# A change to a kernel

A Trainium2 kernel in Tile. Each change is traced through the code before it is run; then its result is given, and at the end why.

## The inputs

From the reference program:

~~~python
D_MODEL = 1024
BATCH = 1
SEQ = 256
DEPTH = 2
GRID_W = 64
CTX_LEN = 256
N_EVEN = (DEPTH + 1) // 2
N_ODD = DEPTH // 2
MIX_WIDTH = D_MODEL
DA_HEADS = 4
DA_DK = 64
DA_DV = 2 * DA_DK
MLA_HEADS = 4
MLA_NOPE = 128
MLA_ROPE = 64
MLA_V = 128
MLA_Q_LORA = 256
MLA_KV_LORA = 128
EV_IN = 3 * DA_HEADS * 2 * DA_DK + MLA_Q_LORA + MLA_KV_LORA + MLA_ROPE
NA_HEADS = 16
NA_DH = 64
NA_KH = 8
NA_KW = 16
D_FF = -(-8 * D_MODEL // (3 * 256)) * 256
ROPE_THETA = 10000.0
Q_BLOCK = 128
EPS = 1e-6
NEG_INF = -1e30
CHUNK = 64
PE_DIM = 256
M_HEADS = 4
M_DK = 256
M_DV = 256
M_QK = M_HEADS * M_DK
M_V = M_HEADS * M_DV
CONV_K = 4
R_HEADS = 4
R_DK = 256
R_DV = 512
R_QK = R_HEADS * R_DK
R_V = R_HEADS * R_DV
ROPE_BASE = 10000.0
D_FF_2 = 4 * D_MODEL
IN_SIZES = (M_QK, M_QK, M_V, M_V, M_HEADS, M_HEADS, R_QK, R_QK, R_V, R_V, D_MODEL, D_MODEL)
N_IN = M_QK * 2 + M_V * 2 + M_HEADS * 2 + R_QK * 2 + R_V * 2 + D_MODEL * 2
F_GATE_OFFSET = M_QK * 2 + M_V * 2 + M_HEADS
def setup_inputs(seed=0):
    out = dict(first_inputs(seed))
    for name, value in second_inputs(seed + 1).items():
        if name != "x":
            out[name + "_2"] = value
    return out
def setup_inputs(seed=0):
    import zlib
    import numpy as np
    out = dict(_drawn_inputs(seed))
    spreads = {}
    factors = {'da_q_g': 5.784,
     'da_k_g': 5.042,
     'da_lq1': 200.0,
     'da_lk1': 3.212,
     'da_lq2': 3.305,
     'mla_q_a_g': 8.0,
     'mla_kv_a_g': 5.48,
     'mla_q_g': 8.0,
     'mla_k_g': 8.0,
     'mla_kr_g': 8.0,
     'na_q_g': 8.0,
     'na_k_g': 8.0,
     'na_rpb': 5.832,
     'conv_b_2': 8.0,
     'm_norm_g_2': 3.234,
     'r_norm_g_2': 3.182,
     'b_ff2_2': 3.392,
     'norm3_g_2': 21.02,
     'b_ff1_2': 3.148}
    for name, (base, spread) in spreads.items():
        noise = np.random.default_rng([zlib.crc32(name.encode()), seed]).standard_normal(out[name].shape)
        drawn = base * np.exp(spread * noise) if base else spread * noise
        out[name] = __import__('jax').numpy.asarray(drawn.astype(out[name].dtype))
    for name, factor in factors.items():
        out[name] = (out[name] * factor).astype(out[name].dtype)
    return out
~~~

## The kernel

This version passes the check below. Parts that the changes do not touch are left out, as marked.

~~~python
import math
import numpy as np
import concourse.bacc as bacc
import concourse.bass as bass
import concourse.tile as tile
from concourse import mybir
from concourse.bass_utils import run_bass_kernel_spmd
F32 = mybir.dt.float32
FR = mybir.dt.float32r
AF = mybir.ActivationFunctionType
OP = mybir.AluOpType
X = mybir.AxisListType.X
PSUM = bass.MemoryType.PSUM
P = 128
D = 1024
EPS = 1e-6
# ... lines 17 to 22 stand in the diff
WIN_AT = {"mq": 0, "mk": 1024, "mv": 2048, "mo": 3072, "rq": 4104, "rk": 5128, "rv": 6152, "rg": 8200, "gm": 10248, "gr": 11272}
COLS = (
    ("mod_b0", 48), ("mod_b1", 48), ("mix_g0", 8), ("mix_g1", 8), ("ffn_g0", 8), ("ffn_g1", 8),
    ("q_a_g", 2), ("kv_a_g", 1), ("mq_g", 1), ("mk_g", 1), ("da_o_g", 1), ("na_q_g", 1), ("na_k_g", 1),
    ("n1g0", 8), ("n1g1", 8), ("n2g0", 8), ("n2g1", 8), ("n3g0", 8), ("n3g1", 8),
    ("b_mq0", 8), ("b_mk0", 8), ("b_rq0", 8), ("b_rk0", 8), ("b_mq1", 8), ("b_mk1", 8), ("b_rq1", 8), ("b_rk1", 8),
    ("cw0", 64), ("cw1", 64), ("cb0", 16), ("cb1", 16), ("mng0", 8), ("mng1", 8), ("rng0", 16), ("rng1", 16),
    ("bf0", 32), ("bf1", 32),
# ... lines 31 to 35 left out
def offsets(spec):
    at, out = 0, {}
    for n, w in spec:
        out[n] = (at, w)
        at += w
    return out, at
COL_AT, NCOL = offsets(COLS)
ROW_AT, NROW = offsets(ROWS)
class Act:
    def __init__(self, net, kt, ntok):
        self.wide = ntok == 512
        n = (kt + 3) // 4
        self.h = [net.slot([P, 4, 512], FR) for _ in range(n)]
        self.l = [net.slot([P, 4, 512], FR) for _ in range(n)] if self.wide else self.h
# ... lines 50 to 64 left out
        return self.h[k // 4][:, k % 4, :self.ntok]
    def mlo(self, k):
        o = 0 if self.wide else 256
        return self.l[k // 4][:, k % 4, o:o + self.ntok]
class Net:
    def __init__(self, tc, a, dbg=None):
        self.tc, self.nc, self.a = tc, tc.nc, a
# ... lines 72 to 77 stand in the diff
        return f"{s}{self.n}"
    def slot(self, shape, dt=F32):
        return self.slots.tile(shape, dt, name=self.uid("a"), tag="a")
    def s2(self, shape=(P, 512), dt=F32):
        return self.scr.tile(list(shape), dt, name=self.uid("s"), tag="s")
    def tiny(self, n, dt=F32):
        return self.tin.tile([P, n], dt, name=self.uid("t"), tag="t" if n <= 16 else f"t{n}")
    def mm(self):
        return self.ps.tile([P, 512], F32, name=self.uid("m"), tag="mm", bufs=4)
    def at(self):
        return self.ps.tile([P, 512], F32, name=self.uid("q"), tag="at", bufs=3)
    def ob(self):
        return self.ps.tile([P, 512], F32, name=self.uid("o"), tag="o", bufs=1)
    def col(self, name, k=None):
        o, w = COL_AT[name]
        return self.pcol[:, o:o + w] if k is None else self.pcol[:, o + k:o + k + 1]
# ... lines 94 to 96 left out
    def chunk(self, src, k0, nk, n):
        nc = self.nc
        raw = self.wp.tile([P, nk, n], F32, name=self.uid("wr"), tag="wr", bufs=4)
        nc.sync.dma_start(raw, src[:, k0:k0 + nk, :])
        hi = self.wp.tile([P, nk, n], FR, name=self.uid("wh"), tag="wh", bufs=5)
        lo = self.wp.tile([P, nk, n], FR, name=self.uid("wl"), tag="wl", bufs=5)
        nc.scalar.copy(hi, raw)
        self.turn += 1
        e = nc.gpsimd if self.turn % self.pool_share == 0 else nc.vector
        e.tensor_tensor(lo, raw, hi.bitcast(F32), op=OP.subtract)
        return hi, lo
    def mm3(self, out, ah, al, bh, bl, first, last):
        nc = self.nc
        nc.tensor.matmul(out, ah, bh, start=first, stop=False)
        nc.tensor.matmul(out, ah, bl, start=False, stop=False)
        nc.tensor.matmul(out, al, bh, start=False, stop=last)
    def gemm(self, src, kt, n, toks, evac, order="k", first=0):
        chunks = [(k, min(2, kt - k)) for k in range(0, kt, 2)]
        chunks = chunks[first // 2:] + chunks[:first // 2]
        outs = [None] * len(toks)
        ws = []
        def run(i, c):
            act, ta, t = toks[i]
            if c == 0:
                outs[i] = self.mm()
            o = outs[i][:, :n]
            (k0, nk), (wh, wl) = chunks[c], ws[c]
            end = c == len(chunks) - 1
            for j in range(nk):
                self.mm3(o, act.hi(k0 + j, ta), act.lo(k0 + j, ta), wh[:, j, :], wl[:, j, :], c == 0 and j == 0, end and j == nk - 1)
            if end:
                evac(t, o)
        if order == "t":
            ws += [self.chunk(src, k0, nk, n) for k0, nk in chunks]
# ... lines 131 to 133 left out
        else:
            for c, (k0, nk) in enumerate(chunks):
                ws.append(self.chunk(src, k0, nk, n))
                for i in range(len(toks)):
                    run(i, c)
    def gemm_t(self, src, kt, act, fs, evac):
        n = act.ntok
        per = 512 // n
        outs = [self.mm() for _ in range(4 // per)]
        for k0 in range(0, kt, 2):
            nk = min(2, kt - k0)
            wh, wl = self.chunk(src, k0, nk, 512)
            for i, f in enumerate(fs):
                o = outs[i // per][:, i % per * n:(i % per + 1) * n]
                c = slice(f * P, (f + 1) * P)
                for j in range(nk):
                    k = k0 + j
                    self.mm3(o, wh[:, j, c], wl[:, j, c], act.mhi(k), act.mlo(k), k == 0 and i % per == 0, k == kt - 1 and i % per == per - 1)
                if k0 + nk == kt and i % per == per - 1:
                    o = outs[i // per]
                    evac(i // per, o if per == 1 else o.rearrange("p (f t) -> p f t", f=2))
    def transpose(self, srcs):
        o = self.at()
        for j, s in enumerate(srcs):
            self.nc.tensor.transpose(o[:, j * P:(j + 1) * P], s, self.ident)
        return o
    def split(self, o, n, act, k, t, scale=None, gains=None):
        nc = self.nc
        src = o[:, :n * P].rearrange("p (j t) -> p j t", t=P)
        h, l = act.hin(k, n, t), act.lon(k, n, t)
        if gains is not None:
            y = self.s2((P, n, P))
            nc.vector.tensor_tensor(y, src, gains[:, :, None].to_broadcast([P, n, P]), op=OP.mult)
            src = y
        if scale is None:
            nc.scalar.copy(h, src)
            self.turn3 = getattr(self, "turn3", 0) + 1
            e = nc.gpsimd if gains is not None and self.turn3 % 2 else nc.vector
            e.tensor_tensor(l, src, h.bitcast(F32), op=OP.subtract)
        else:
            nc.scalar.activation(h, src, AF.Copy, scale=scale)
            nc.vector.scalar_tensor_tensor(l, src, scale, h.bitcast(F32), op0=OP.mult, op1=OP.subtract)
    def rsqrt(self, var, n):
        r = self.tiny(n)
        self.nc.gpsimd.tensor_tensor(r, var, self.mhalf[:, :n], op=OP.pow)
        return r
    def rstd(self, x):
        nc = self.nc
        ss = self.tiny(2)
# ... lines 183 to 188 left out
    def normed(self, x, act, t, a, b=None):
        nc = self.nc
        r = self.rstd(x)
        for j in range(2):
# ... lines 193 to 199 left out
            for i in range(4):
# ... lines 201 to 204 left out
                else:
                    nc.scalar.activation(y[:, c], o[:, c], AF.Identity, scale=a[:, k:k + 1], bias=b[:, k:k + 1])
            y = y.rearrange("p (j t) -> p j t", t=P)
            h = act.hin(4 * j, 4, t)
            nc.scalar.copy(h, y)
            nc.vector.tensor_tensor(act.lon(4 * j, 4, t), y, h.bitcast(F32), op=OP.subtract)
    def raw(self, o):
        r = self.s2()[:, :o.shape[1]]
        self.nc.scalar.copy(r, o)
        return r
    def head_rms(self, o, g, d):
        nc = self.nc
        sq = self.s2()
        nc.scalar.activation(sq[:, :g * d], o, AF.Square)
        ss = self.tiny(g)
        nc.vector.tensor_reduce(ss, sq[:, :g * d].rearrange("p (g d) -> p g d", d=d), axis=X, op=OP.add)
        m = self.tiny(g)
        nc.vector.tensor_scalar(m, ss, 1.0 / d, EPS, op0=OP.mult, op1=OP.add)
        return self.rsqrt(m, g)
    def scaled(self, o, r, g, d):
        y = self.s2()
        self.nc.vector.tensor_tensor(y[:, :g * d].rearrange("p (g d) -> p g d", d=d), o.rearrange("p (g d) -> p g d", d=d),
                                     r[:, :, None].to_broadcast([P, g, d]), op=OP.mult)
        return y
    def rope(self, q, tab, t, g, gain):
# ... lines 230 to 244 left out
        nc.vector.tensor_tensor(yv, yv, zv, op=OP.add)
        return y
    def softmax(self, o, n, scale, sums):
        nc = self.nc
        mx = self.tiny(1)
        nc.vector.tensor_reduce(mx, o[:, :n], axis=X, op=OP.max)
        nm = self.tiny(1)
        self.last = nc.vector.tensor_scalar(nm, mx, -scale, None, op0=OP.mult)
        e = self.s2()
        nc.scalar.activation(e[:, :n], o[:, :n], AF.Exp, scale=scale, bias=nm, accum_out=sums)
        return e
    def pv(self, out, e, n, vs):
        nc = self.nc
        nk = n // P
        o = self.transpose([e[:, i * P:(i + 1) * P] for i in range(nk)])
        pt = self.s2()
        self.turn2 = getattr(self, "turn2", 0) + 1
        if self.turn2 % 2:
            nc.scalar.copy(pt[:, :n], o[:, :n])
        else:
            nc.vector.tensor_copy(pt[:, :n], o[:, :n])
        for i in range(nk):
            nc.tensor.matmul(out, pt[:, i * P:(i + 1) * P], vs[i], start=(i == 0), stop=(i == nk - 1))
    def gates(self, l, idx, conds):
        nc = self.nc
        gt = self.slot([P, 2, D])
        for c in range(conds):
            for j in range(2):
                o = self.at()
# ... lines 274 to 277 left out
                nc.scalar.copy(gt[:, c, j * 512:(j + 1) * 512], o)
        return gt
    def modulation(self, l, k0, k1, conds, pool=(), early=False):
        nc = self.nc
        m, acc = self.mod[l], self.macc
        box = {}
        def step(k):
            if early:
                if k % 2 == 0:
                    box[0] = self.slot([P, 2, D])
                    nc.sync.dma_start(box[0], self.a["mod_w"][l, k:k + 2].rearrange("k p d -> p k d"))
                w = box[0][:, k % 2, :]
            else:
                w = self.kp.tile([P, D], F32, name=self.uid("mw"), tag="mw", bufs=2)
                nc.sync.dma_start(w, self.a["mod_w"][l, k])
            for c in range(conds):
                for j in range(2):
                    s = slice(j * 512, (j + 1) * 512)
                    out = w[:, s] if c == conds - 1 else self.kp.tile([P, 512], F32, name=self.uid("mj"), tag="mj", bufs=2)
# ... lines 297 to 305 stand in the diff
                    nc.vector.tensor_tensor(m[:, c, k0:k1], acc[:, l, 0, c, k0:k1], acc[:, l, 1, c, k0:k1], op=OP.add)
# ... lines 307 to 315 stand in the diff
        self.nc.vector.scalar_tensor_tensor(a, m[:, c, shift * 8 + 8:shift * 8 + 16], 1.0, g, op0=OP.add, op1=OP.mult)
        return a, m[:, c, shift * 8:shift * 8 + 8]
    def add_gated(self, xt, gate):
        def evac(nb):
            def f(t, o):
                x, c = xt(t)
                s = slice(nb * 512, (nb + 1) * 512)
                tmp = self.s2()
                self.nc.vector.tensor_tensor(tmp, o, gate[:, c, s], op=OP.mult)
                self.nc.gpsimd.tensor_tensor(x[:, s], x[:, s], tmp, op=OP.add)
            return f
        return evac
    def run(self):
        tc, nc, a = self.tc, self.nc, self.a
        with tc.tile_pool(name="k", bufs=1) as self.keep, tc.tile_pool(name="w", bufs=1) as self.wp, \
                tc.tile_pool(name="a", bufs=12) as self.slots, tc.tile_pool(name="s", bufs=14) as self.scr, \
                tc.tile_pool(name="t", bufs=24) as self.tin, tc.tile_pool(name="ps", bufs=1, space=PSUM) as self.ps:
            with tc.tile_pool(name="k1", bufs=1) as self.kp:
                self.constants()
                self.first()
            with tc.tile_pool(name="k2", bufs=1, reuse_waits="tile") as self.kp:
                self.second()
    def const(self, name, shape):
        t = (self.keep if name in ("pcol", "ident", "gb") else self.kp).tile(shape, F32, name=name, tag=name)
        self.nc.sync.dma_start(t, self.a[name])
        return t
    def constants(self):
# ... lines 343 to 349 left out
        self.macc = self.kp.tile([P, 2, 2, 2, 48], F32, name="macc")
        self.mod = [self.kp.tile([P, 2, 48], F32, name=f"mod{l}") for l in range(2)]
        self.pcol = self.const("pcol", [P, NCOL])
        for f in self.modulation(0, 0, 16, 2, {(k, 1) for k in range(16) if k % 3}, early=True):
            f()
        self.side = self.modulation(0, 16, 40, 2, {(k, 1) for k in range(16, 40)})
# ... lines 356 to 367 left out
    def first(self):
# ... lines 369 to 371 left out
        for n in ("da_q", "da_k", "ml_q", "ml_k"):
            c = self.kp.tile([P, 2, 64], F32, name="c" + n)
            s = self.kp.tile([P, 2, 64], F32, name="s" + n)
# ... lines 375 to 377 left out
        lam = self.lam()
        aff = [self.affine(0, 0, self.col("mix_g0"), c) for c in range(2)]
        h = Act(self, 8, 512)
        for t in TOK:
            x, c = self.token(t)
            self.normed(x, h, t, *aff[c])
        y = self.even(h, tabs, lam)
# ... lines 385 to 390 stand in the diff
            self.gemm(a["w_out"][0, nb], 8, 512, [(y, t, t) for t in TOK], ev(nb), first=4)
        self.dbg("x_mix0", self.x)
        self.dbg("c_mix0", self.ctx)
        aff = [self.affine(0, 3, self.col("ffn_g0"), c) for c in range(2)]
        h = Act(self, 8, 512)
        for t in TOK:
            x, c = self.token(t)
            self.normed(x, h, t, *aff[c])
        self.side = self.modulation(0, 40, 48, 2) + self.modulation(1, 0, 16, 2) + self.modulation(1, 16, 48, 1)
        self.swiglu(0, h, TOK, [4, 4, 3], 2)
# ... lines 401 to 406 stand in the diff
            x, c = self.token(t)
            self.normed(x, hx if t < 2 else hc, t % 2, *aff[c])
        y = self.odd(hx, hc)
        gate = self.gates(1, 2, 1)
        ev = self.add_gated(self.token, gate)
        for nb in range(2):
            self.gemm(a["w_out"][1, nb], 8, 512, [(y, t, t) for t in range(2)], ev(nb), first=4)
        self.dbg("x_mix1", self.x)
        aff = self.affine(1, 3, self.col("ffn_g1"), 0)
# ... lines 416 to 420 left out
    def lam(self):
        nc = self.nc
        s = self.tiny(2)
        for i, (q, k) in enumerate((("lq1", "lk1"), ("lq2", "lk2"))):
            junk = self.s2()
            nc.vector.scalar_tensor_tensor(junk[:, :64], self.row(q), 1.0, self.row(k), op0=OP.mult, op1=OP.mult,
                                           accum_out=s[:, i:i + 1])
        e = self.tiny(2)
        nc.scalar.activation(e, s, AF.Exp)
        lam = self.kp.tile([P, 1], F32, name="lam")
        nc.vector.scalar_tensor_tensor(lam, e[:, 0:1], 0.8 - 0.6 * math.exp(-0.3 * 0), e[:, 1:2], op0=OP.add, op1=OP.subtract)
        return lam
    def even(self, h, tabs, lam):
        nc, a = self.nc, self.a
        toks = [(h, t, t) for t in TOK]
        dqT, dkT = self.slot([P, 4, 512]), self.slot([P, 4, 512])
        dv = self.slot([P, 4, 512])
        def qk(dst, name):
            def f(t, o):
                o = self.raw(o)
                q = self.scaled(o, self.head_rms(o, 8, 64), 8, 64)
                y = self.rope(q.rearrange("p (g d) -> p g d", d=64), tabs[name], t, 8, self.row(name))
                o2 = self.transpose([y[:, i * P:(i + 1) * P] for i in range(4)])
                nc.scalar.copy(dst[:, :, t * P:(t + 1) * P], o2.rearrange("p (j t) -> p j t", t=P))
            return f
        cT = Act(self, 3, 512)
        rT = self.slot([P, 4, 512])
        def low(t, o):
            ss = self.tiny(3)
# ... lines 450 to 452 left out
            for i, (c0, n) in enumerate(parts):
                nc.scalar.activation(junk[:, c0:c0 + n], o[:, c0:c0 + n], AF.Square, scale=n ** -0.5, accum_out=ss[:, i:i + 1])
            m = self.tiny(3)
            nc.vector.tensor_scalar(m, ss, EPS, None, op0=OP.add)
            r = self.rsqrt(m, 3)
            q = self.s2()
            for i, (c0, n) in enumerate(parts):
# ... lines 460 to 462 left out
            o2 = self.transpose([q[:, 0:P], q[:, P:2 * P], q[:, 2 * P:3 * P], k[:, 0:P]])
            self.split(o2, 3, cT, 0, t, gains=self.pcol[:, COL_AT["q_a_g"][0]:COL_AT["q_a_g"][0] + 3])
            nc.scalar.copy(rT[:, 2, t * P:(t + 1) * P], o2[:, 384:512])
        self.gemm(a["ev1"], 8, 448, toks, low)
        self.gemm(a["ev0"][0], 8, 512, toks, qk(dqT, "da_q"))
        self.gemm(a["ev0"][1], 8, 512, toks, qk(dkT, "da_k"))
        self.gemm(a["ev0"][2], 8, 512, toks, lambda t, o: nc.scalar.copy(dv[:, t, :], o))
        y = Act(self, 8, 512)
        self.diff_attend(y, dqT, dkT, dv, lam)
        qT, kT = self.slot([P, 4, 512]), self.slot([P, 4, 512])
        mv = self.slot([P, 4, 512])
        def uq(b):
            def f(t, o):
                o = self.raw(o)
                q = self.scaled(o, self.head_rms(o, 2, 192), 2, 192)[:, :384].rearrange("p (g d) -> p g d", d=192)
                y = self.rope(q[:, :, 128:192], tabs["ml_q"], t, 2, self.row("ml_q"))
                o2 = self.transpose([q[:, 0, 0:P], q[:, 1, 0:P], y[:, 0:P]])
                nc.scalar.activation(qT[:, 2 * b:2 * b + 2, t * P:(t + 1) * P], o2[:, :256].rearrange("p (j t) -> p j t", t=P),
                                     AF.Copy, scale=self.col("mq_g"))
                nc.vector.tensor_copy(rT[:, b, t * P:(t + 1) * P], o2[:, 256:384])
            return f
        def ukv(b):
            def f(t, o):
                ov = self.raw(o).rearrange("p (g d) -> p g d", d=256)
                sq = self.s2()
                sv = sq[:, :256].rearrange("p (g d) -> p g d", d=P)
                nc.scalar.activation(sv, ov[:, :, 0:P], AF.Square)
                ss, m = self.tiny(2), self.tiny(2)
                nc.vector.tensor_reduce(ss, sv, axis=X, op=OP.add)
                nc.vector.tensor_scalar(m, ss, 1.0 / P, EPS, op0=OP.mult, op1=OP.add)
                r = self.rsqrt(m, 2)
                k = self.s2()
                nc.vector.tensor_tensor(k[:, :256].rearrange("p (g d) -> p g d", d=P), ov[:, :, 0:P],
                                        r[:, :, None].to_broadcast([P, 2, P]), op=OP.mult)
                nc.scalar.copy(mv[:, t, b * 256:(b + 1) * 256].rearrange("p (g d) -> p g d", d=P), ov[:, :, P:256])
                o2 = self.transpose([k[:, 0:P], k[:, P:2 * P]])
                nc.scalar.activation(kT[:, 2 * b:2 * b + 2, t * P:(t + 1) * P], o2[:, :256].rearrange("p (j t) -> p j t", t=P),
                                     AF.Copy, scale=self.col("mk_g"))
            return f
        for b in range(2):
            self.gemm(a["uq"][b], 2, 384, [(cT, t, t) for t in TOK], uq(b))
# ... lines 504 to 559 stand in the diff
        kT = [self.slot([P, 4, 512]) for _ in range(2)]
        vt = [self.slot([P, 4, 512]) for _ in range(2)]
        xt = [(hx, 0, 0), (hx, 1, 1)]
        ct = [(hc, 0, 2), (hc, 1, 3)]
        qg = self.kp.tile([P, 1], F32, name="qg")
        nc.vector.tensor_scalar(qg, self.col("na_q_g"), 64 ** -0.5, None, op0=OP.mult)
        def qk(dst, g):
            def f(t, o):
                o = self.raw(o)
                q = self.scaled(o, self.head_rms(o, 8, 64), 8, 64)
                o2 = self.transpose([q[:, i * P:(i + 1) * P] for i in range(4)])
                nc.scalar.activation(dst[:, :, t * P:(t + 1) * P], o2.rearrange("p (j t) -> p j t", t=P), AF.Copy, scale=g)
            return f
        y = Act(self, 8, 256)
        for b in range(2):
# ... lines 575 to 599 stand in the diff
        n = h.ntok
        b0 = 0
        ev = None
        for nb in parts:
            hid = Act(self, 2 * nb, n)
            for b in range(nb):
                box = {}
                def evac(i, o, b=b, box=box, hid=hid):
                    if (i % 2 if n == 512 else i) == 0:
                        box[0] = self.s2(o.shape)
                        nc.scalar.activation(box[0], o, AF.Silu)
                        return
                    s = box.pop(0)
                    self.last = nc.vector.tensor_tensor(s, s, o, op=OP.mult)
                    hi, lo = (hid.mhi(2 * b + i // 2), hid.mlo(2 * b + i // 2)) if n == 512 else hid.m2(2 * b)
                    nc.scalar.copy(hi, s)
                    e = nc.gpsimd if (b + i // 2) % 2 else nc.vector
                    e.tensor_tensor(lo, s, hi.bitcast(F32), op=OP.subtract)
# ... lines 618 to 623 stand in the diff
                self.gemm(src, 2 * nb, 512, [(hid, t, t) for t in tiles], ev(nb2))
            b0 += nb
    def bias_row(self, l, at, n=512):
        b = self.s2()
        self.nc.sync.dma_start(b[:, :n], self.a["brow"][l:l + 1, at:at + n].to_broadcast([P, n]))
        return b
    def second(self):
        nc, a = self.nc, self.a
        self.onesm = self.kp.tile([P, P], F32, name="onesm")
# ... lines 633 to 651 left out
    def layer(self, l):
# ... lines 653 to 657 left out
        for t in range(2):
            self.normed(x[:, t, :], h, t, self.col(f"n1g{l}"))
        def conv(dst, name, c0):
            def evac(b):
                def f(i, o):
                    acc = self.s2((P, 2, 256))
                    z = self.s2((P, 2, 256))
                    for j in range(2):
                        k = 4 * b + 2 * i + j
                        ch = c0 + k
                        w = lambda q: self.col(f"cw{l}", q * 16 + ch)
                        nc.scalar.activation(z[:, j, :], o[:, j, :], AF.Identity, bias=self.col(f"b_{name}{l}", k))
                        nc.scalar.activation(acc[:, j, :], z[:, j, :], AF.Identity, scale=w(3), bias=self.col(f"cb{l}", ch))
                        for q in (2, 1, 0):
                            s = 3 - q
                            nc.vector.scalar_tensor_tensor(acc[:, j, s:], z[:, j, :256 - s], w(q), acc[:, j, s:], op0=OP.mult, op1=OP.add)
                    nc.scalar.activation(z, acc, AF.Tanh, scale=0.5)
                    k = 4 * b + 2 * i
                    nc.vector.scalar_tensor_tensor(dst[:, k:k + 2, :], z, 1.0, acc, op0=OP.add, op1=OP.mult)
# ... lines 677 to 679 left out
        mv = self.slot([P, 2, D])
        for b in range(2):
            bias = self.bias_row(l, b * 512)
            self.gemm(win("mv", b), 8, 512, xt(h), lambda t, o, b=b, bias=bias: nc.vector.tensor_tensor(
                mv[:, t, b * 512:(b + 1) * 512], o, bias, op=OP.add))
# ... lines 685 to 690 left out
        for hd in range(4):
            o = self.at()
            for k in range(2):
                nc.tensor.matmul(o[:, :256], mk[:, 2 * hd + k, 0:P], mq[:, 2 * hd + k, :], start=(k == 0), stop=(k == 1))
            for k in range(2):
                nc.tensor.matmul(o[:, 256:384], mk[:, 2 * hd + k, P:256], mq[:, 2 * hd + k, P:256], start=(k == 0), stop=(k == 1))
            s = self.s2()
            nc.vector.scalar_tensor_tensor(s[:, :384], o[:, :384], 256 ** -0.5 * 0.25, dt[:, hd, :], op0=OP.mult, op1=OP.mult)
            c = slice(hd * 256, (hd + 1) * 256)
            for t in range(2):
                o = self.at()
                parts = ((0, 0),) if t == 0 else ((P, 0), (256, 1))
                for rhs, dst in ((None, o[:, 256:257]), (mv, o[:, 0:256])):
                    for i, (at, kt) in enumerate(parts):
                        nc.tensor.matmul(dst, s[:, at:at + P], self.onesm[:, 0:1] if rhs is None else rhs[:, kt, c],
                                         start=(i == 0), stop=(i == len(parts) - 1))
                den = self.tiny(1)
                nc.scalar.activation(den, o[:, 256:257], AF.Abs)
                r = self.tiny(1)
                nc.vector.tensor_tensor(r, den, em[:, t * 4 + hd:t * 4 + hd + 1], op=OP.max)
                nc.vector.reciprocal(r, r)
                sc, b = self.layernorm(o[:, 0:256], r)
                nc.scalar.activation(ym[:, t, c], o[:, 0:256], AF.Identity, scale=sc, bias=b)
# ... lines 714 to 733 left out
        def turn(dst, name):
            def evac(b):
                def f(i, o):
                    k = 4 * b + 2 * i
                    z, cz, sz = (self.s2((P, 2, 256)) for _ in range(3))
                    for j in range(2):
                        nc.scalar.activation(z[:, j, :], o[:, j, :], AF.Identity, bias=self.col(f"b_{name}{l}", k + j))
                    nc.vector.tensor_tensor(cz, z, cosb, op=OP.mult)
                    nc.gpsimd.tensor_tensor(sz, z, sinb, op=OP.mult)
                    nc.vector.tensor_tensor(dst[:, k, :], cz[:, 0, :], sz[:, 1, :], op=OP.subtract)
                    nc.vector.tensor_tensor(dst[:, k + 1, :], sz[:, 0, :], cz[:, 1, :], op=OP.add)
                return f
            for b in range(2):
                self.gemm_t(win(name, b), 8, h, range(4), evac(b))
# ... lines 748 to 750 left out
        for b in range(4):
            bias = self.bias_row(l, 2048 + b * 512)
# ... lines 753 to 755 left out
        for hd in range(4):
# ... lines 757 to 775 left out
            bias = self.bias_row(l, 4096 + hd * 512)
            act = yr[hd] = Act(self, 4, 256)
            def rg(t, o, hd=hd, yn=yn, bias=bias, act=act):
# ... lines 779 to 783 left out
                o2 = self.transpose([z[:, i * P:(i + 1) * P] for i in range(4)])
# ... lines 785 to 790 left out
            def f(t, o):
                c = slice(b * 512, (b + 1) * 512)
                nc.vector.scalar_tensor_tensor(gr[:, t, c], gr[:, t, c], 1.0, o, op0=OP.add, op1=OP.mult)
                nc.gpsimd.tensor_tensor(mg[:, t, c], mg[:, t, c], gr[:, t, c], op=OP.add)
# ... lines 795 to 803 left out
            def f(t, o):
                c = slice(b * 512, (b + 1) * 512)
                nc.vector.tensor_tensor(x[:, t, c], x[:, t, c], o, op=OP.add)
# ... lines 807 to 813 left out
        for b in range(2):
            bias = self.s2()
# ... lines 816 to 848 left out
            def f(t, o):
                c = slice(b * 512, (b + 1) * 512)
                th = self.s2()
                nc.scalar.activation(th, o, AF.Tanh, scale=0.5)
                nc.vector.scalar_tensor_tensor(th, th, 1.0, pe[:, t, c], op0=OP.add, op1=OP.mult)
                nc.vector.scalar_tensor_tensor(x[:, t, c], th, 0.5, x[:, t, c], op0=OP.mult, op1=OP.add)
# ... lines 855 to 858 left out
    def tanh_gate(self, dst, l, name, at, h):
        nc = self.nc
        for b in range(2):
            bias = self.bias_row(l, at + b * 512)
            def f(t, o, b=b, bias=bias):
                z = self.s2()
                nc.vector.tensor_tensor(z, o, bias, op=OP.add)
                nc.scalar.activation(dst[:, t, b * 512:(b + 1) * 512], z, AF.Tanh, scale=0.5)
            self.gemm(self.a["win"][l, WIN[name][0] + b], 8, 512, [(h, 0, 0), (h, 1, 1)], f)
    def layernorm(self, o, r):
# ... lines 869 to 871 left out
        mv = self.tiny(2)
# ... lines 873 to 892 left out
        wh, wl = self.s2((P, 8, 8), FR), self.s2((P, 8, 8), FR)
        nc.scalar.copy(wh, raw)
        nc.vector.tensor_tensor(wl, raw, wh.bitcast(F32), op=OP.subtract)
# ... lines 896 to 906 left out
        na, e, d, s, s2, q, mn, lf = (g() for _ in range(8))
# ... lines 908 to 912 left out
        v.tensor_tensor(s2, s, s, op=OP.mult)
# ... lines 914 to 977 left out
def layout(i):
# ... lines 979 to 1015 left out
    rpb = np.where(ok[None], f["na_rpb"][0][:, dr, dc], np.float32(NEG))
# ... lines 1017 to 1036 left out
    pr = {}
# ... lines 1038 to 1040 left out
        pr[n] = f["da_" + n][0]
# ... lines 1042 to 1046 left out
    ar, ac = (t // 64)[:, None] * inv, (t % 64)[:, None] * inv
# ... lines 1048 to 1072 left out
~~~

## The check

Each version is built for the chip and then run in the instruction-level simulator with its race detector on. The run must end, and the outputs must be finite and agree with the reference within bounds. A version can fail by a data race, a semaphore race, a deadlock, NaN or inf, wrong values, a read of memory that it has not written, or a refusal by the build. The simulator fills memory that was never written with NaN and refuses most reads of bytes that still belong to an earlier tile. Tile gives a tile its slot at its first write; tiles of one tag take their slots in the order in which the code first writes them, while other ready work may be reordered; a deadlock over slots is found when the kernel is built. The race detector takes semaphore waits and drains, with what follows from them, as order. Queue order serves between TensorE's matmuls and transposes, except in the row-tile case below; on another engine it does not order a compute instruction's write after an earlier compute instruction's read, whatever the distance. It also counts as data races, when nothing orders them, two engines on one PSUM bank and 32-partition quadrant, reads included; two matmuls from different row tiles of one tiling mode into one bank and quadrant; and two Pool instructions in which different Q7 cores both read or both write the same 16 partitions, the cores being counted from each operand's start partition. A wait on an engine's compute instruction covers its earlier compute instructions. Most reads of SBUF or PSUM bytes last written under another tensor's name are refused, padding included.

## Change 1, to the kernel above

~~~diff
--- before.py
+++ after.py
@@ -17,6 +17,7 @@
 NEG = -1e30
 FT = 22
 TOK = (2, 3, 0, 1)
+ENGINES = {mybir.EngineType.PE, mybir.EngineType.Activation, mybir.EngineType.DVE}
 WIN = {}
 for _n, _b in (("mq", 2), ("mk", 2), ("mv", 2), ("mo", 2), ("rq", 2), ("rk", 2), ("rv", 4), ("rg", 4), ("gm", 2), ("gr", 2)):
     WIN[_n] = (sum(b for _, b in WIN.values()), _b)
@@ -72,6 +73,7 @@
         self.dbg = dbg or (lambda *x: None)
         self.n = 0
         self.turn = 0
+        self.late = [[]]
         self.pool_share = 3
     def uid(self, s):
         self.n += 1
@@ -297,9 +299,13 @@
                     ac = acc[:, l, j, c, k:k + 1]
                     if (k, c) in pool:
                         nc.gpsimd.tensor_tensor(out, w[:, s], self.cb[:, c, s], op=OP.mult)
-                        nc.scalar.activation(out, out, AF.Copy, accum_out=ac)
+                        self.late[-1].append(lambda out=out, ac=ac: nc.scalar.activation(out, out, AF.Copy, accum_out=ac))
                     else:
                         nc.vector.scalar_tensor_tensor(out, w[:, s], 1.0, self.cb[:, c, s], op0=OP.mult, op1=OP.mult, accum_out=ac)
+            self.late[-1].append(lambda: end(k))
+            if early:
+                self.settle()
+        def end(k):
             if k == k1 - 1:
                 o, _ = COL_AT[f"mod_b{l}"]
                 for c in range(conds):
@@ -307,9 +313,18 @@
                     nc.vector.tensor_tensor(m[:, c, k0:k1], m[:, c, k0:k1], self.pcol[:, o + k0:o + k1], op=OP.add)
         return [lambda k=k: step(k) for k in range(k0, k1)]
     def chores(self, ins, n):
+        if len(self.late) > 2:
+            for f in self.late.pop(0):
+                f()
+        self.late.append([])
         with self.tc.issue_after(ins.ins):
             for _ in range(min(n, len(self.side))):
                 self.side.pop(0)()
+    def settle(self):
+        for fs in self.late:
+            for f in fs:
+                f()
+        self.late = [[]]
     def affine(self, l, shift, g, c):
         a = self.tiny(8)
         m = self.mod[l]
@@ -385,6 +400,7 @@
         self.dbg("mod0", self.mod[0])
         self.load_x()
         assert not self.side
+        self.settle()
         gate = self.gates(0, 2, 2)
         ev = self.add_gated(self.token, gate)
         for nb in range(2):
@@ -401,6 +417,7 @@
         self.dbg("x_0", self.x)
         self.dbg("c_0", self.ctx)
         assert not self.side
+        self.settle()
         aff = [self.affine(1, 0, self.col("mix_g1"), c) for c in range(2)]
         hx, hc = Act(self, 8, 256), Act(self, 8, 256)
         for t in TOK:
@@ -504,56 +521,181 @@
         kvA = _Shift(cT, 2)
         for b in range(2):
             self.gemm(a["ukv"][b], 1, 512, [(kvA, t, t) for t in TOK], ukv(b))
+        self.latent_attend(y, qT, kT, rT, mv)
+        return y
+    def attend(self, units, tiles, side=0):
+        nc = self.nc
+        steps = {}
+        def at(step, rank, fn):
+            steps.setdefault(step, []).append((rank, len(steps.get(step, [])), fn))
+        for k, u in enumerate(units):
+            d = {}
+            def score(u=u, d=d):
+                d["o"] = u["score"]()
+            def largest(u=u, d=d):
+                d["nm"] = []
+                for o in d["o"]:
+                    if u.get("bias"):
+                        u["bias"](o)
+                    mx, nm = self.tiny(1), self.tiny(1)
+                    nc.vector.tensor_reduce(mx, o[:, :u["n"]], axis=X, op=OP.max)
+                    self.last = nc.vector.tensor_scalar(nm, mx, -u["scale"], None, op0=OP.mult)
+                    d["nm"].append(nm)
+            def expo(u=u, d=d):
+                d["e"] = []
+                for o, nm, sm in zip(d["o"], d["nm"], u["sums"]):
+                    e = self.s2()
+                    nc.scalar.activation(e[:, :u["n"]], o[:, :u["n"]], AF.Exp, scale=u["scale"], bias=nm, accum_out=sm)
+                    d["e"].append(e)
+            def mix(u=u, d=d):
+                if u.get("mix"):
+                    u["mix"](d["e"])
+                if side:
+                    self.chores(self.last, side)
+            def turn(u=u, d=d):
+                d["pt"] = self.transpose([d["e"][0][:, i * P:(i + 1) * P] for i in range(u["n"] // P)])
+            def move(u=u, d=d, k=k):
+                n = u["n"]
+                pt = self.s2()
+                if k % 2:
+                    nc.scalar.copy(pt[:, :n], d["pt"][:, :n])
+                else:
+                    nc.vector.tensor_copy(pt[:, :n], d["pt"][:, :n])
+                d["pt"] = pt
+            def value(u=u, d=d):
+                out, vs = u["out"](), u["vs"]
+                for i, v in enumerate(vs):
+                    nc.tensor.matmul(out, d["pt"][:, i * P:(i + 1) * P], v, start=(i == 0), stop=(i == len(vs) - 1))
+            at(k, 3, score)
+            at(k, 4, largest)
+            at(k, 7, expo)
+            at(k + 1, 2, mix)
+            at(k + 2, 6, turn)
+            at(k + 3, 1, move)
+            at(k + 3, 5, value)
+            for lag, rank, fn in tiles.get(k, ()):
+                at(k + 3 + lag, rank, fn)
+        with self.tc.manual_schedule(engines=ENGINES):
+            for step in sorted(steps):
+                for _, _, fn in sorted(steps[step], key=lambda x: x[:2]):
+                    fn()
+    def closing(self, box, r, g, d, rms, done):
+        nc = self.nc
+        m = {}
+        def first():
+            m["q"] = self.scaled(box["out"], r(), g, d)
+        def square():
+            m["sq"] = self.s2()
+            nc.scalar.activation(m["sq"], m["q"], AF.Square)
+        def mean():
+            ss, m["m"] = self.tiny(g), self.tiny(g)
+            nc.vector.tensor_reduce(ss, m["sq"].rearrange("p (g d) -> p g d", d=d), axis=X, op=OP.add)
+            nc.vector.tensor_scalar(m["m"], ss, 1.0 / d, EPS, op0=OP.mult, op1=OP.add)
+            m["r"] = self.rsqrt(m["m"], g)
+        def second():
+            m["q"] = self.scaled(m["q"], m["r"], g, d)
+        def turn():
+            m["o"] = self.transpose([m["q"][:, i * P:(i + 1) * P] for i in range(4)])
+        def end():
+            done(m["o"])
+        if not rms:
+            return [(1, 0, first), (2, 8, turn), (3, 0, end)]
+        return [(1, 0, first), (1, 9, square), (2, 0, mean), (3, 0, second), (4, 8, turn), (5, 0, end)]
+    def diff_attend(self, y, dqT, dkT, dv, lam):
+        nc = self.nc
+        og = self.kp.tile([P, 1], F32, name="og")
+        nc.vector.tensor_scalar(og, self.col("da_o_g"), 1.0 - (0.8 - 0.6 * math.exp(-0.3 * 0)), None, op0=OP.mult)
+        units, tiles = [], {}
         for t in TOK:
             k0 = 0 if t < 2 else 256
             n = 512 - k0
             tq = slice(t * P, (t + 1) * P)
-            out = self.ob()
-            sm = self.tiny(4)
+            sm = self.tiny(8)
+            box = {}
             for hd in range(4):
-                o = self.mm()
-                r = slice((hd % 2) * 64, (hd % 2) * 64 + 64)
-                nc.tensor.matmul(o[:, :n], qT[:, hd, tq], kT[:, hd, k0:512], start=True, stop=False)
-                nc.tensor.matmul(o[:, :n], rT[r, hd // 2, tq], rT[r, 2, k0:512], start=False, stop=True)
-                e = self.softmax(o, n, 192 ** -0.5, sm[:, hd:hd + 1])
-                self.chores(self.last, 1)
-                self.pv(out[:, hd * P:(hd + 1) * P], e, n, [mv[:, (k0 // P) + i, hd * P:(hd + 1) * P] for i in range(n // P)])
-            r = self.tiny(4)
-            nc.vector.reciprocal(r, sm)
-            q = self.scaled(out, r, 4, P)
-            o2 = self.transpose([q[:, i * P:(i + 1) * P] for i in range(4)])
-            self.split(o2, 4, y, 4, t)
-        return y
-    def diff_attend(self, y, dqT, dkT, dv, lam):
-        nc = self.nc
-        og = self.kp.tile([P, 1], F32, name="og")
-        nc.vector.tensor_scalar(og, self.col("da_o_g"), 1.0 - (0.8 - 0.6 * math.exp(-0.3 * 0)), None, op0=OP.mult)
+                def score(hd=hd, n=n, tq=tq, k0=k0):
+                    out = []
+                    for i in range(2):
+                        o = self.mm()
+                        r = slice(i * 64, (i + 1) * 64)
+                        nc.tensor.matmul(o[:, :n], dqT[r, hd, tq], dkT[r, hd, k0:512], start=True, stop=True)
+                        out.append(o)
+                    return out
+                def mix(es, hd=hd, n=n, sm=sm):
+                    c = self.tiny(1)
+                    nc.vector.reciprocal(c, sm[:, 4 + hd:5 + hd])
+                    nc.vector.tensor_scalar(c, c, sm[:, hd:hd + 1], lam, op0=OP.mult, op1=OP.mult)
+                    self.last = nc.vector.scalar_tensor_tensor(es[0][:, :n], es[1][:, :n], c, es[0][:, :n], op0=OP.mult, op1=OP.subtract)
+                def out(hd=hd, box=box):
+                    if hd == 0:
+                        box["out"] = self.ob()
+                    return box["out"][:, hd * P:(hd + 1) * P]
+                units.append(dict(score=score, n=n, scale=64 ** -0.5, sums=[sm[:, hd:hd + 1], sm[:, 4 + hd:5 + hd]], mix=mix, out=out,
+                                  vs=[dv[:, (k0 // P) + i, hd * P:(hd + 1) * P] for i in range(n // P)]))
+            def r(sm=sm):
+                r = self.tiny(4)
+                nc.vector.reciprocal(r, sm[:, 0:4])
+                nc.vector.tensor_scalar(r, r, -1.0, None, op0=OP.mult)
+                return r
+            tiles[len(units) - 1] = self.closing(box, r, 4, P, True, lambda o, t=t: self.split(o, 4, y, 0, t, scale=og))
+        self.attend(units, tiles, 1)
+    def latent_attend(self, y, qT, kT, rT, mv):
+        nc = self.nc
+        units, tiles = [], {}
         for t in TOK:
             k0 = 0 if t < 2 else 256
             n = 512 - k0
             tq = slice(t * P, (t + 1) * P)
-            out = self.ob()
+            sm = self.tiny(4)
+            box = {}
+            for hd in range(4):
+                def score(hd=hd, n=n, tq=tq, k0=k0):
+                    o = self.mm()
+                    r = slice((hd % 2) * 64, (hd % 2) * 64 + 64)
+                    nc.tensor.matmul(o[:, :n], qT[:, hd, tq], kT[:, hd, k0:512], start=True, stop=False)
+                    nc.tensor.matmul(o[:, :n], rT[r, hd // 2, tq], rT[r, 2, k0:512], start=False, stop=True)
+                    return [o]
+                def out(hd=hd, box=box):
+                    if hd == 0:
+                        box["out"] = self.ob()
+                    return box["out"][:, hd * P:(hd + 1) * P]
+                units.append(dict(score=score, n=n, scale=192 ** -0.5, sums=[sm[:, hd:hd + 1]], out=out,
+                                  vs=[mv[:, (k0 // P) + i, hd * P:(hd + 1) * P] for i in range(n // P)]))
+            def r(sm=sm):
+                r = self.tiny(4)
+                nc.vector.reciprocal(r, sm)
+                return r
+            tiles[len(units) - 1] = self.closing(box, r, 4, P, False, lambda o, t=t: self.split(o, 4, y, 4, t))
+        self.attend(units, tiles, 1)
+    def near_attend(self, y, b, qT, kT, vt):
+        nc, a = self.nc, self.a
+        units, tiles = [], {}
+        for t in range(2):
             sm = self.tiny(8)
-            for hd in range(4):
-                es = []
-                for i in range(2):
-                    o = self.mm()
-                    r = slice(i * 64, (i + 1) * 64)
-                    nc.tensor.matmul(o[:, :n], dqT[r, hd, tq], dkT[r, hd, k0:512], start=True, stop=True)
-                    es.append(self.softmax(o, n, 64 ** -0.5, sm[:, 4 * i + hd:4 * i + hd + 1]))
-                c = self.tiny(1)
-                nc.vector.reciprocal(c, sm[:, 4 + hd:5 + hd])
-                nc.vector.tensor_scalar(c, c, sm[:, hd:hd + 1], lam, op0=OP.mult, op1=OP.mult)
-                c2 = nc.vector.scalar_tensor_tensor(es[0][:, :n], es[1][:, :n], c, es[0][:, :n], op0=OP.mult, op1=OP.subtract)
-                self.chores(c2, 1)
-                self.pv(out[:, hd * P:(hd + 1) * P], es[0], n, [dv[:, (k0 // P) + i, hd * P:(hd + 1) * P] for i in range(n // P)])
-            r = self.tiny(4)
-            nc.vector.reciprocal(r, sm[:, 0:4])
-            nc.vector.tensor_scalar(r, r, -1.0, None, op0=OP.mult)
-            q = self.scaled(out, r, 4, P)
-            q = self.scaled(q, self.head_rms(q, 4, P), 4, P)
-            o2 = self.transpose([q[:, i * P:(i + 1) * P] for i in range(4)])
-            self.split(o2, 4, y, 0, t, scale=og)
+            box = {}
+            for hh in range(8):
+                pr, r = hh // 2, slice((hh % 2) * 64, (hh % 2) * 64 + 64)
+                def score(t=t, hh=hh, pr=pr, r=r, box=box):
+                    if hh % 4 == 0:
+                        box["b"] = self.wp.tile([P, 4, 256], F32, name=self.uid("bi"), tag="wr", bufs=4)
+                        nc.sync.dma_start(box["b"], a["rpb"][t, 2 * b + hh // 4])
+                    o = self.at()
+                    nc.tensor.matmul(o, qT[r, 4 * b + pr, t * P:(t + 1) * P], kT[r, pr, :], start=True, stop=True)
+                    return [o]
+                def bias(o, hh=hh, box=box):
+                    nc.vector.tensor_tensor(o[:, :256], o[:, :256], box["b"][:, hh % 4, :], op=OP.add)
+                def out(hh=hh, box=box):
+                    if hh == 0:
+                        box["out"] = self.ob()
+                    return box["out"][:, hh * 64:(hh + 1) * 64]
+                units.append(dict(score=score, bias=bias, n=512, scale=1.0, sums=[sm[:, hh:hh + 1]], out=out,
+                                  vs=[vt[:, j, hh * 64:hh * 64 + 64] for j in range(4)]))
+            def rr(sm=sm):
+                r = self.tiny(8)
+                nc.vector.reciprocal(r, sm)
+                return r
+            tiles[len(units) - 1] = self.closing(box, rr, 8, 64, False, lambda o, t=t: self.split(o, 4, y, 4 * b, t))
+        self.attend(units, tiles)
     def odd(self, hx, hc):
         nc, a = self.nc, self.a
         qT = self.slot([P, 8, 256])
@@ -575,25 +717,7 @@
             self.gemm(a["od"][2 + b], 8, 512, ct + xt, qk(kT[b], self.col("na_k_g")))
             self.gemm(a["od"][b], 8, 512, xt, qk(qT[:, 4 * b:4 * b + 4, :], qg))
             self.gemm(a["od"][4 + b], 8, 512, xt + ct, lambda t, o, b=b: nc.scalar.copy(vt[b][:, t, :], o))
-            for t in range(2):
-                out = self.ob()
-                sm = self.tiny(8)
-                for q4 in range(2):
-                    bias = self.wp.tile([P, 4, 256], F32, name=self.uid("bi"), tag="wr", bufs=4)
-                    nc.sync.dma_start(bias, a["rpb"][t, 2 * b + q4])
-                    for i in range(4):
-                        hh = 4 * q4 + i
-                        pr, r = hh // 2, slice((hh % 2) * 64, (hh % 2) * 64 + 64)
-                        o = self.mm() if hh % 2 else self.at()
-                        nc.tensor.matmul(o, qT[r, 4 * b + pr, t * P:(t + 1) * P], kT[b][r, pr, :], start=True, stop=True)
-                        nc.vector.tensor_tensor(o[:, :256], o[:, :256], bias[:, i, :], op=OP.add)
-                        e = self.softmax(o, 512, 1.0, sm[:, hh:hh + 1])
-                        self.pv(out[:, hh * 64:hh * 64 + 64], e, 512, [vt[b][:, j, hh * 64:hh * 64 + 64] for j in range(4)])
-                r = self.tiny(8)
-                nc.vector.reciprocal(r, sm)
-                q = self.scaled(out, r, 8, 64)
-                o2 = self.transpose([q[:, i * P:(i + 1) * P] for i in range(4)])
-                self.split(o2, 4, y, 4 * b, t)
+            self.near_attend(y, b, qT, kT[b], vt[b])
         return y
     def swiglu(self, l, h, tiles, parts, conds):
         nc, a = self.nc, self.a
@@ -618,6 +742,8 @@
                 self.gemm_t(a["ffi"][l, b0 + b], 8, h, (0, 2, 1, 3) if n == 512 else (0, 1, 2, 3), evac)
                 self.chores(self.last, 6)
             if ev is None:
+                if l == 0:
+                    self.settle()
                 ev = self.add_gated(self.token, self.gates(l, 5, conds))
             for nb2 in range(2):
                 src = a["ffo"][l, nb2][:, 2 * b0:2 * (b0 + nb), :]
~~~

### Trace

1. Hunks in order.
- `ENGINES`: a set of PE, Activation and DVE, passed to `manual_schedule`.
- `self.late = [[]]`: a list of lists of deferred callables.
- `modulation.step`: for pairs in `pool`, the `nc.scalar.activation(out, out, AF.Copy, accum_out=ac)` is deferred. The closing sum moves to `end(k)`, also deferred. Early steps settle at once.
- `chores`: pops one old list when `len(self.late) > 2`, then appends a new one. `settle` runs everything left.
- `first`: two `settle()` calls, and one more in `swiglu` for `l == 0`.
- `attend`, `closing`, `diff_attend`, `latent_attend`, `near_attend`: the attention loops become a software pipeline over units. Tags touched include "mm" (4), "at" (3), "o" (1), "s" (14), "t" (24), "mw" (2), "mj" (2), "wr" (4).
- `odd`: calls `near_attend`.

2. Order in `attend`. In step s the sort gives move(s-3) rank 1, mix(s-1) rank 2 with its chores, score(s) 3, largest(s) 4, value(s-3) 5, turn(s-2) 6, expo(s) 7. The closing pieces are at ranks 0, 8 and 9. The index inside each tuple is the list length at insertion, so ties keep insertion order and functions are never compared. Under `manual_schedule(engines=ENGINES)` this is the order on PE, Activation and DVE.

3. Is the single "o" bank free when the next tile takes it? For the first tile of `diff_attend` the last unit is 3, so value(3) runs in step 6. `first` of the closing reads `box["out"]` at 3+3+1 = 7, rank 0. Unit 4 calls `self.ob()` in value(4), step 7, rank 5. The reader precedes the new writer, so the bank is free. For `near_attend` the last unit is 7: value(7) is in step 10, `first` in step 11 rank 0, value(8) in step 11 rank 5. Same result.

4. Does "at" with three slots suffice? In `near_attend` each step needs score(s) and turn(s-2). turn(s-3) was freed by move(s-3) at rank 1, and score(s-1) by expo(s-1) in the previous step. The closing transpose comes in step 12 at rank 8, after expo(12), and its reader is in step 13 at rank 0. At most two are live at once, so three slots suffice.

5. Does "mm" suffice? `diff_attend` takes two per unit, both read by largest and expo in the same step. Four slots cover two units. For "s" the live set in a middle step is two e of unit s, two of s-1 until mix, e0 of s-2, pt of s-3, and up to three closing tiles, about nine of 14. For "t" the live set is two `sm`, four mx/nm, c, r, and closing's ss, m, r, well below 24. Each is released by an earlier piece in the order.

6. Are the sums written before they are read? In `diff_attend`, `sums=[sm[:, hd:hd+1], sm[:, 4+hd:5+hd]]` is written in expo(k), and mix(k) in step k+1 reads both. `r` reads `sm[:, 0:4]` in step 7, after expo(3) in step 3. In the near case all eight columns are written by step 7 and read in step 11. All these reads find written bytes.

7. Deferred work in the early part: with `early`, `self.settle()` runs after each step, so the activation and `end(k)` follow at once, and `self.late` is `[[]]` when `self.side` is built. The closures bind `out=out, ac=ac`, and `k` is a parameter of `step`. Indices agree with the old code.

8. Deferred work in `diff_attend`. `self.side = self.modulation(0, 16, 40, 2, {(k, 1) for k in range(16, 40)})`: every step has c = 1 on Pool and c = 0 on DVE. For c = 1, `out = w[:, s] if c == conds - 1`, so Pool writes into the "mw" tile itself, and the deferred activation reads and writes that same tile. The tile is therefore held until the deferred call. Tag "mw" has `bufs=2`.

9. The calls by hand.
- Call 1 (pipeline step 1, mix(0)): length 1, nothing popped, `late = [[], [s16]]`. w16 takes slot 0.
- Call 2 (step 2): length 2, not > 2, nothing popped, `late = [[], [s16], [s17]]`. w17 takes slot 1.
- Call 3 (step 3): length 3, the pop returns the empty first list. No activation is issued. `late = [[s16], [s17], [s18]]`. w18 asks for a slot: its `nc.sync.dma_start(w, ...)` must wait for the release of w16.
- Call 4 (step 4): pops `[s16]` and only here issues the two activations on w16.

10. Can w18 wait for call 4 without a cycle? In call 3 the c = 0 part is `nc.vector.scalar_tensor_tensor(out, w[:, s], ...)`, a DVE instruction that reads w18. In DVE order it stands in step 3 at rank 2, before largest(3) at rank 4. expo(3) on Activation, step 3 rank 7, reads `nm` from largest(3). The s16 activations stand on Activation in step 4, rank 2, after expo(3). So: s16 activation after expo(3), expo(3) after largest(3), largest(3) after the DVE product on w18, that product after the w18 load, the load after the release of w16, and the release after the s16 activation. The cycle is closed.

11. Does anything open it? The load itself is on sync, outside `ENGINES`, but its obstacle is the slot, not its place in a queue. Pool is also free but holds no needed release. `issue_after` only adds edges. Both DVE and Activation are ScalarE/VectorE strict FIFOs by the Trainium skill's "TensorE: Matmul & The Clock Gate", so the chip could not overtake either. Reordering by the scheduler is what the manual schedule removes on both engines.

12. Remaining places. In `swiglu` the side steps have no `pool` pairs, so their "mw" tiles are not held by deferred calls; only `end` is deferred, and `settle()` precedes `gates(l, 5, conds)`. `affine(1, ...)` follows a `settle()`. In `near_attend`, "wr" tiles are loaded every fourth unit with `side=0`. The bias tile is bound through `box["b"]` and read in the same step it is used, so the rebind at `hh == 4` does no harm. No value fault is seen.

13. Forecast. The only fault found is certain under the order given: a third "mw" tile is wanted while the two existing ones wait for activations that are issued in later calls, behind work that waits for the third tile. It is met when the kernel is built, before any value can be wrong. The remaining doubt is how strictly `manual_schedule` holds the traced order, since its body is not printed. A deadlock over slots is expected.

Verdict before the run: it deadlocks (chance of passing: 7 in 100).

### Result

The version deadlocked.

~~~text
DeadlockException: Deadlock detected!
Tile mw317_1323 (needed by I-1324, InstDMACopy from kernel.py::294) is waiting for a slot of tag 'mw' of pool 'k1' (bufs=2); all of that tag's slots are held by mw291_1262, mw303_1290.
Tile wh852_2888 (needed by I-2890, InstTensorCopy from kernel.py::105) is waiting for a slot of tag 'wh' of pool 'w' (bufs=5); all of that tag's slots are held by wh546_1958, wh587_2084, wh628_2210, wh663_2300, wh845_2854.
Tile wr871_3022 (needed by I-3023, InstDMACopy from kernel.py::102) is waiting for a slot of tag 'wr' of pool 'w' (bufs=4); all of that tag's slots are held by wr851_2886, wr854_2916, wr857_2946, wr864_2988.
If the tiles on a line above must be live at the same time, raise bufs= for their tag or give some of them another tag.
  line 1195, in kernel: with tile.TileContext(nc) as tc:
~~~

## Trying a fix

Steps 9 and 10 found it: mw291_1262 and mw303_1290 are w16 and w17, and mw317_1323 is w18, refused at `bufs=2`. The `wh` and `wr` lines name later tiles, likely stalled behind it. A repair can issue w16's activations before w18 is asked for; a third slot would cost space.

~~~diff
--- before.py
+++ after.py
@@ -314,5 +314,5 @@
         return [lambda k=k: step(k) for k in range(k0, k1)]
     def chores(self, ins, n):
-        if len(self.late) > 2:
+        if len(self.late) > 1:
             for f in self.late.pop(0):
                 f()
~~~

Call 2 now pops the empty list and call 3 pops `[s16]` before w18 is loaded. Those activations need only the Pool products of call 1, so w16 is released and two slots suffice at every later call, also across the two attention parts. No space is added, and one whole call still lies between product and sum. The risk is a second fault hidden by the first: the `wh` or `wr` lines, or a race in the new pipeline. Chance of passing: 77 in 100.

The patched version passed the check.

The pass confirms that the third "mw" tile gets its slot with `bufs=2`, that the `wh` and `wr` waits vanish with it, and that no second fault was hidden; the patched version was not run on a chip. The patch cures the fault and adds no more order than needed. It gives up one call of the deferral and keeps the rest of the pipeline. The printed lines show no other place to mend.

## Why change 1 failed

A slot is freed only after its tile's last access. In a fixed engine order, that access must not stand behind work that waits for the same slot. The rule shows in the tag's two slots and in the order that `attend` sorts. Before the change, `modulation.step` issued the in-place activation right after the Pool product, so each tile's last access was traced before the next tile was loaded.

On a chip. The build stops while the instructions are being ordered, so no program exists and nothing reaches a chip.

The trace in hindsight. The forecast was right. Steps 8 to 10 decided it: in-place output, pops counted call by call, then the cycle through `largest` and `expo`. Recounting gives the same lists and the same call 4.

Step 5 is false where it counts "two e of unit s, two of s-1 until mix" together: mix(s-1) has rank 2 and expo(s) rank 7, so they never coincide. Nor do e0 of s-2 and the pt of s-3 outlast ranks 6 and 5 to meet the e of s, and closing holds at most two "s" tiles, not three. At most five "s" tiles are live in that order, for example two e of s-1, e0 of s-2, the pt of s-3 and one of closing after rank 1. Fourteen still suffice, and the pass of the patched version agrees. The same step's list for "t" also joins tiles that never coincide: `c` is used up at rank 2, before `mx` and `nm` are written at rank 4. It is an upper bound, and 24 suffice.

Step 11 rested on the unprinted body of `manual_schedule`. The result settles that doubt: the traced order did not let the scheduler escape the cycle.

To carry over. When the last reader of a rotating tile is deferred through a queue of lists, run the first calls by hand, empty starting list included, and check that the tile's deferred work is issued before the load that needs its slot, given `bufs`. Then follow the fixed engine order to see whether that load's consumers stand ahead of the deferred work.
